# A change to a kernel

A Trainium2 kernel in Tile for eight cores. Each change is traced through the code before it is run; then its result is given, and at the end why.

## The inputs

From the reference program:

~~~python
D_MODEL = 1024
BATCH = 1
SEQ = 512
DEPTH = 2
CTX_LEN = 256
GRID_W = 64
HEAD_DIM = 64
N_Q_HEADS = 8
N_KV_HEADS = 2
Q_PER_KV = N_Q_HEADS // N_KV_HEADS
ATTN_WIDTH = N_Q_HEADS * HEAD_DIM
KV_WIDTH = N_KV_HEADS * HEAD_DIM
WINDOW = 128
Q_BLOCK = 128
ROPE_BASE = 10000.0
ROPE_PAIRS_PER_AXIS = HEAD_DIM // 4
CONV_WIDTH = 256
CONV_K = 3
SSM_WIDTH = 256
SSM_GROUP = 16
SSM_GROUPS = SSM_WIDTH // SSM_GROUP
SSM_STATE = 64
MIX_WIDTH = ATTN_WIDTH + CONV_WIDTH + SSM_WIDTH
IN_WIDTH = ATTN_WIDTH + 2 * KV_WIDTH + 3 * CONV_WIDTH + SSM_WIDTH
D_FF = 4 * D_MODEL
N_MOD = 6
EPS = 1e-6
NEG_INF = -1e30
kernel_name = 'hybrid_dit_parallel_groups'
~~~

The reference program's inputs, by name, type and shape, before any split over the cores:

~~~text
x: bfloat16 [1, 512, 1024]
c: bfloat16 [1, 1024]
ctx: bfloat16 [1, 256, 1024]
c_ctx: bfloat16 [1024]
w_ada: bfloat16 [2, 1024, 6144]
b_ada: bfloat16 [2, 6144]
norm_g: bfloat16 [2, 4, 1024]
w_in: bfloat16 [2, 1024, 1792]
conv_w: bfloat16 [2, 3, 256]
attn_sink: bfloat16 [2, 8]
ssm_lam_re: bfloat16 [2, 2, 16, 64]
ssm_lam_im: bfloat16 [2, 2, 16, 64]
ssm_log_dt: bfloat16 [2, 2, 16]
ssm_b_re: bfloat16 [2, 2, 16, 64, 16]
ssm_b_im: bfloat16 [2, 2, 16, 64, 16]
ssm_c_re: bfloat16 [2, 2, 16, 16, 64]
ssm_c_im: bfloat16 [2, 2, 16, 16, 64]
ssm_d: bfloat16 [2, 256]
w_glu: bfloat16 [2, 256, 256]
b_glu: bfloat16 [2, 256]
w_out: bfloat16 [2, 1024, 1024]
w_mlp_in: bfloat16 [2, 1024, 4096]
w_mlp_out: bfloat16 [2, 4096, 1024]
~~~

## The kernel

This version passes the check below. Parts that the changes do not touch are left out, as marked.

~~~python
import contextlib
import numpy as np
import ml_dtypes
import concourse.bass as bass
from concourse import mybir
A = mybir.AluOpType
AF = mybir.ActivationFunctionType
AX = mybir.AxisListType
BF = mybir.dt.bfloat16
F32 = mybir.dt.float32
RG = [list(range(8))]
ALL = ("core_a", "core_b", "hbm")
EPS = 1e-6
TWO_PI = 6.283184
MAGIC = 12582912.0
def input_shard_spec():
    return {
        "x": (None, ALL, None),
        "ctx": (None, ALL, None),
        "c": (None, ALL),
        "c_ctx": (ALL,),
        "w_ada": (None, ALL, None),
        "conv_w": (None, None, ALL),
        "attn_sink": (None, ALL),
        "ssm_lam_re": (None, None, ALL, None),
        "ssm_lam_im": (None, None, ALL, None),
        "ssm_log_dt": (None, None, ALL),
        "ssm_b_re": (None, None, ALL, None, None),
        "ssm_b_im": (None, None, ALL, None, None),
        "ssm_c_re": (None, None, ALL, None, None),
        "ssm_c_im": (None, None, ALL, None, None),
        "ssm_d": (None, ALL),
        "w_mlp_in": (None, None, ALL),
        "w_mlp_out": (None, ALL, None),
    }
def _constants():
    bf = ml_dtypes.bfloat16
    eye = np.eye(128, dtype=np.float32)
    out = {}
    out["ident"] = eye.astype(bf)
    a = np.arange(128)
    up = np.where(a[None, :] >= a[:, None], 0.0, -1e30)
    lo = np.where(a[None, :] <= a[:, None], 0.0, -1e30)
    out["mask"] = np.stack([up, lo], 1).astype(bf)
    perm = np.zeros((128, 128), np.float32)
    for d in range(128):
        b = d % 32
        pair = d + 16 if b < 16 else d - 16
        perm[pair, d] = 1.0
    out["perm"] = perm.astype(bf)
    t = np.arange(512)
    freqs = 10000.0 ** (-np.arange(16, dtype=np.float32) / 16)
    cos = np.zeros((128, 512), np.float32)
    sin = np.zeros((128, 512), np.float32)
    for d in range(128):
        e = d % 64
        pos = (t // 64) if e < 32 else (t % 64)
        ang = pos.astype(np.float32) * freqs[e % 16]
        cos[d] = np.cos(ang)
        sin[d] = np.sin(ang) * (-1.0 if (e % 32) < 16 else 1.0)
    out["rope"] = np.stack([cos, sin], 1).astype(bf)
    selu = np.zeros((128, 2, 240), np.float32)
    for g in range(2):
        for i in range(16):
            selu[96 + 16 * g + i, g, 112 + i] = 1.0
    out["selu"] = selu.astype(bf)
    sely = np.zeros((128, 2, 8, 32), np.float32)
    for g in range(2):
        for j in range(8):
            for i in range(16):
                sely[16 * j + i, g, j, 16 * g + i] = 1.0
    out["sely"] = sely.astype(bf)
    brev = np.zeros((128, 128), np.float32)
    for j in range(8):
        for i in range(16):
            brev[16 * (7 - j) + i, 16 * j + i] = 1.0
    out["brev"] = brev.astype(bf)
    jj = np.zeros((128, 2, 9), np.float32)
    jj[:] = np.arange(9)
    out["jpow"] = jj
    rc = np.zeros((128, 2, 96), np.float32)
    rc[:, 0, :] = np.arange(96)
    rc[:, 1, :] = 95 - np.arange(96)
    out["rotc"] = rc
    return out
def kernel(tc, ins, outs):
    nc = tc.nc
    out = outs[0]
    V, S, G, T = nc.vector, nc.scalar, nc.gpsimd, nc.tensor
    pid = nc.sync.partition_id()
    kvh = nc.sync.snap(pid >> 2)
    def tt(o, a, b, op=A.mult, eng=None):
        (eng or V).tensor_tensor(out=o, in0=a, in1=b, op=op)
    def ts(o, a, s1, op0, s2=None, op1=None, eng=None):
        if op1 is None:
            (eng or V).tensor_scalar(out=o, in0=a, scalar1=s1, scalar2=None, op0=op0)
        else:
            (eng or V).tensor_scalar(out=o, in0=a, scalar1=s1, scalar2=s2, op0=op0, op1=op1)
    def act(o, a, f, **k):
        S.activation(out=o, in_=a, func=f, **k)
    def mm(o, l, r, start, stop):
        T.matmul(out=o, lhsT=l, rhs=r, start=start, stop=stop)
    with tc.sbuf_pool(name="cst", bufs=1) as cst, tc.sbuf_pool(name="wk", bufs=1) as wk, tc.sbuf_pool(
        name="rot", bufs=2
    ) as rot, tc.psum_pool(name="ps", bufs=8) as pp, contextlib.ExitStack() as stk:
        stk.enter_context(tc.manual_schedule())
        uid = [0]
        def sb(shape, dt, name, pool=None, tag=None):
            return (pool or wk).tile(shape, dt, name=name, tag=tag or name)
        def psum(dt=F32):
            uid[0] += 1
            return pp.tile([128, 512 if dt == F32 else 1024], dt, name="ps%d" % uid[0], tag="ps")
        con = {}
        S.preload_act_table_set("natural_log_exp_and_others")
        def const(name, q=None, tl=None):
            arr = CONST[name]
            h = nc.inline_tensor(arr, name="c_" + name)
            tl = tl or sb(list(arr.shape), BF if arr.dtype != np.float32 else F32, "k_" + name, cst)
            (q or nc.sync).dma_start(out=tl[:], in_=h[:])
            con[name] = tl
            return tl
        CONST = _constants()
        def load(o, i, q=None):
            (q or nc.sync).dma_start(out=o, in_=i)
        crow = sb([2, 128], BF, "crow")
        load(crow[0:1, :], ins["c"][:, :])
        load(crow[1:2, :], ins["c_ctx"][:].unsqueeze(0))
        ident = const("ident", nc.scalar)
        wada = [[sb([128, n], BF, "wada%d_%d" % (l, i), tag="wada%d" % i) for i, n in enumerate((2048, 4096))] for l in range(2)]
        def load_ada(l, i, step=2048):
            lo, n = (0, 2048) if i == 0 else (2048, 4096)
            for q in range(0, n, step):
                load(wada[l][i][:, q : q + step], ins["w_ada"][l, :, lo + q : lo + q + step])
        load_ada(0, 0, 1024)
        xt = sb([96, 1024], BF, "xt")
        load(xt[0:64, :], ins["x"][0])
        load(xt[64:96, :], ins["ctx"][0])
        dtr = sb([4, 2], BF, "dtr")
        load(dtr[:], ins["ssm_log_dt"].rearrange("l d g -> (l d) g"), nc.scalar)
        rows2 = sb([72, 128], BF, "rows2")
        load(rows2[0:64, :], ins["norm_g"].rearrange("l i (k p) -> (l i k) p", p=128), nc.scalar)
        load(rows2[64:68, :], ins["ssm_lam_re"].rearrange("l d g n -> (l d) (g n)"), nc.scalar)
        load(rows2[68:72, :], ins["ssm_lam_im"].rearrange("l d g n -> (l d) (g n)"), nc.scalar)
        jpow = const("jpow", nc.scalar)
        rows1 = sb([96, 128], BF, "rows1")
        load(rows1[:], ins["b_ada"].rearrange("l (a b) -> (l a) b", b=128))
        win = [sb([128, 8, 320], BF, "win%d" % l) for l in range(2)]
        def load_win(l):
            wi = ins["w_in"][l].rearrange("(k p) n -> p k n", p=128)
            cols = [(192 + 32 * j, 32, pid * 32 + 768 + 256 * j) for j in range(4)]
            cols += [(0, 64, pid * 64)] + [(64 + 64 * j, 64, kvh * 64 + 512 + 128 * j) for j in range(2)]
            return [
                lambda o=o, n=n, i=i: load(win[l][:, :, o : o + n], wi[:, :, bass.ds(i, n)]) for o, n, i in cols
            ]
        winp0 = load_win(0)
        for f in winp0:
            f()
        braw = [sb([128, 4, 16], BF, "braw%d" % r) for r in range(2)]
        craw = [sb([128, 64], BF, "craw%d" % r) for r in range(2)]
        cn = ("ssm_c_re", "ssm_c_im")
        for r in range(2):
            load(craw[r][:], ins[cn[r]].rearrange("l d g i n -> (l d g i) n"))
        dr = sb([4, 16], BF, "dr")
        load(dr[:], ins["ssm_d"].rearrange("l (g i) -> (l g) i", g=2))
        cwr = sb([6, 32], BF, "cwr")
        load(cwr[:], ins["conv_w"].rearrange("l t c -> (l t) c"))
        snk = sb([1, 2], BF, "snk")
        load(snk[:], ins["attn_sink"].rearrange("l o -> o l"))
        for r, bn in enumerate(("ssm_b_re", "ssm_b_im")):
            load(braw[r][:], ins[bn].rearrange("l d g n i -> (g n) (l d) i"))
        wglu = [sb([128, 8, 256], BF, "wglu%d" % l, tag="wglu") for l in range(2)]
        bglu = [sb([128, 256], BF, "bglu%d" % l, tag="bglu") for l in range(2)]
        wout = [sb([128, 8, 1024], BF, "wout%d" % l, tag="wout") for l in range(2)]
        w1 = [sb([128, 8, 512], BF, "w1_%d" % l, tag="w1") for l in range(2)]
        w2 = [sb([128, 4, 1024], BF, "w2_%d" % l, tag="w2") for l in range(2)]
        def load_glu(l):
            load(wglu[l][96:128], ins["w_glu"][l].rearrange("(r p) n -> p r n", p=32))
            load(bglu[l][96:97, :], ins["b_glu"][l].unsqueeze(0))
        def load_out(l):
            for h in range(2):
                rs = slice(4 * h, 4 * h + 4)
                for p0, n, c0 in ((0, 64, 0), (64, 32, 512), (96, 32, 768)):
                    load(
                        wout[l][p0 : p0 + n, rs],
                        ins["w_out"][l, c0 + 4 * n * h : c0 + 4 * n * h + 4 * n, :].rearrange("(r p) n -> p r n", p=n),
                    )
        def load_mlp1(l):
            v1 = ins["w_mlp_in"][l].rearrange("(k p) n -> p k n", p=128)
            for q in range(0, 8, 2):
                load(w1[l][:, q : q + 2], v1[:, q : q + 2])
        def load_mlp2(l):
            v2 = ins["w_mlp_out"][l].rearrange("(k p) n -> p k n", p=128)
            for q in range(0, 4, 2):
                load(w2[l][:, q : q + 2], v2[:, q : q + 2])
        def gate(dst, src):
            G.tensor_copy(out=dst, in_=src)
        dtx = sb([4, 2, 64], BF, "dtx")
        G.tensor_copy(out=dtx[:], in_=dtr[:].unsqueeze(2).to_broadcast([4, 2, 64]))
        onesd = sb([128, 128], BF, "onesd")
        G.memset(onesd[:], 1.0 / 1024)
        one = sb([128, 128], BF, "one")
        G.memset(one[:], 1.0)
        nident = sb([128, 128], BF, "nident")
        G.tensor_scalar(out=nident[:], in0=ident[:], scalar1=-1.0, scalar2=None, op0=A.mult)
        epsb = sb([128, 1], F32, "epsb")
        G.memset(epsb[:], EPS)
# ... lines 207 to 214 left out
        def warm(n, rhs=None):
            p = psum()
            r = cp[:, 2].rearrange("p r j i -> p (r j i)") if rhs is None else rhs
            for q in range(n):
                mm(p[:, 0 : r.shape[-1]], onesd[:], r, True, True)
        def transpose_rows(src, n, name, dt=F32, m=128):
            p = psum(BF)
            T.transpose(out=p[0:m, 0:n], in_=src, identity=ident[0:n, 0:n])
            o = sb([m, n], dt, name)
            V.tensor_copy(out=o[:], in_=p[0:m, 0:n])
            return o
# ... lines 226 to 237 left out
        def mod_mm(l, i, now=True):
            n = 16 if i == 0 else 32
            p = psum()
            for q in range(n):
                mm(p[:, 2 * q : 2 * q + 2], wada[l][i][:, 128 * q : 128 * q + 128], csil[:], True, True)
            mine = sb([128, n * 2], F32, "modm%d%d" % (l, i))
            def out_():
                act(mine[:], p[:, 0 : 2 * n], AF.Copy)
                return mine
            return out_() if now else out_
        def mod_ag(l, i, mine):
            n = 16 if i == 0 else 32
            every = sb([128, 8, n * 2], F32, "mode%d%d" % (l, i), tag="mode%d" % i)
            with tc.collective(replica_groups=RG, shared_outs=[every[:]], sems=1, stream="mod%d%d" % (l, i)) as ccx:
                (r,) = ccx.sems
                k = ccx.remote_dma_broadcast_einops(every[:], mine[:], remote_sem=r, repeat="R p f -> S p R f")
                ccx.wait_inc(r, k, acquire=[every[:]])
            return every
        def mod_sum(l, i, every):
            m0, m1 = (0, 2) if i == 0 else (2, 6)
            n = (m1 - m0) * 8
            mv = modv[l][:, m0:m1].rearrange("p m k v -> p (m k v)")
            V.tensor_reduce(out=mv, in_=every[:].rearrange("p r f -> p f r"), axis=AX.X, op=A.add)
            mv3 = modv[l][:, m0:m1].rearrange("p m k v -> p (m k) v")
            b0 = 48 * l + 8 * m0
            tt(mv3, mv3, badd[:, b0 : b0 + n].unsqueeze(2).to_broadcast([128, n, 2]), A.add)
# ... lines 264 to 293 left out
        def reduce_turns(o, a, tmp, eng=None):
            ts(tmp, a, MAGIC, A.add, -MAGIC, A.add, eng=eng)
            tt(o, a, tmp, A.subtract, eng=eng)
# ... lines 297 to 319 left out
        def gvec(l, i):
            return r2[:, 32 * l + 8 * i : 32 * l + 8 * i + 8].unsqueeze(2).to_broadcast([128, 8, 2])
        def expand(vec, F, name, dt=BF):
            o = sb([128, 8, F], dt, name, tag=name[:-2])
            G.tensor_copy(out=o[:, :, 0:64], in_=vec[:, :, 0:1].to_broadcast([128, 8, 64]))
            if F > 64:
                G.tensor_copy(out=o[:, :, 64:96], in_=vec[:, :, 1:2].to_broadcast([128, 8, 32]))
            return o
        def scale_col(l, mi, gi, name):
            v = sb([128, 8, 2], F32, name + "v")
            V.scalar_tensor_tensor(out=v[:], in0=modv[l][:, mi], scalar=1.0, in1=gvec(l, gi), op0=A.add, op1=A.mult)
            return v
        def affine_vecs(l, mi, gi, F, name):
            shb = sb([128, 8, 2], BF, "shb" + name, tag="shb" + name[:-2])
            G.tensor_copy(out=shb[:], in_=modv[l][:, mi - 1])
            return expand(scale_col(l, mi, gi, "S" + name)[:], F, "S" + name), shb
        def gate_vec(l, mi, gi, F, name):
            v = sb([128, 8, 2], F32, name + "v")
            tt(v[:], modv[l][:, mi], gvec(l, gi))
            return expand(v[:], F, name)
        def ag_tiles(F, tag):
            return [
                sb([128, 2, 8, 2, F], BF, "ag%s0" % tag, rot, tag="ag0"),
                sb([128, 8, 4, F], BF, "ag%s1" % tag, rot, tag="ag1"),
            ]
        AGP = ((0, 2), (2, 4), (4, 8))
        def ag_piece(ag, q):
            return ag[0][:, q] if q < 2 else ag[1][:]
# ... lines 348 to 365 left out
        ag = ag_tiles(96, "x0")
        with tc.collective(replica_groups=RG, shared_outs=[t[:] for t in ag], sems=3, stream="agx0") as c:
            ns = []
            for q, (k0, k1) in enumerate(AGP):
# ... lines 370 to 378 left out
                ns.append(
                    c.remote_dma_broadcast_einops(
                        ag_piece(ag, q), a0[:, s4], remote_sem=c.sems[q], repeat="R p k f -> S p R k f"
                    )
                )
            for q in range(3):
                c.wait_inc(c.sems[q], ns[q], acquire=[ag_piece(ag, q)])
        cmat = sb([128, 2, 4, 16], F32, "cmat")
        for r in range(2):
# ... lines 388 to 390 left out
        QT = sb([128, 768], BF, "QT")
        KT = sb([128, 768], BF, "KT")
# ... lines 393 to 415 left out
        def rotation(l, eng):
            ls = slice(2 * l, 2 * l + 2)
            tt(
                rang[:, 1, ls],
                phi[:, ls].unsqueeze(2).to_broadcast([128, 2, 96]),
                rotc[:],
                eng=eng,
            )
            ts(rang[:, 0, ls], rang[:, 1, ls], 0.25, A.add, eng=eng)
            if eng is not G:
                turn(l)
        def turn(l):
            ls = slice(2 * l, 2 * l + 2)
            reduce_turns(rang[:, :, ls], rang[:, :, ls], rangt[:, :, ls])
# ... lines 430 to 480 left out
                def P(r, step):
                    v = pw[:, r, ld, :]
                    return v if step > 0 else pw[:, r, ld, ::-1]
# ... lines 484 to 493 left out
                def PB(r):
                    v = pw[:, r, ld, 0:8] if d == 1 else pw[:, r, ld, 7::-1]
                    return v.unsqueeze(2).to_broadcast([128, 8, 16])
# ... lines 497 to 511 left out
        def ssm_matrices(l):
# ... lines 513 to 541 left out
            kd = nc.dram_tensor("kd%d" % l, [64, 240], BF)
# ... lines 543 to 550 left out
        def ssm_flip(l, kmr):
            p = psum()
            mm(p[:, 0:256], brev[:], kmr[:].rearrange("p g c -> p (g c)"), True, True)
            km = sb([128, 2, 128], BF, "km%d" % l)
            act(km[:].rearrange("p g c -> p (g c)"), p[:, 0:256], AF.Copy)
            return km
# ... lines 557 to 570 left out
        def stage(parts, Gx, sc, F, tag, tiles, wn, fill=lambda: None):
# ... lines 572 to 575 left out
            def gated(q):
                tt(mg[:, 4 * q : 4 * q + 4], parts[q], Gx[:, 4 * q : 4 * q + 4, 0:F])
                if q == 0:
                    for sl in (A0, A1):
                        tt(pre[:, 0, sl], mg[:, sl], Sx[:, sl, 0:F])
                        tt(pre[:, 1, sl], h[:, sl, 0:F], Sx[:, sl, 0:F])
# ... lines 582 to 594 left out
            def upd(sl, eng=None, first=True):
                if first:
                    tt(mg[:, sl], mg[:, sl], rs[:, 0:2], eng=eng)
                tt(h[:, sl, 0:F], h[:, sl, 0:F], mg[:, sl], A.add, eng=eng)
            def scl(sl, eng=None):
                tt(a[:, sl], h[:, sl, 0:F], Sx[:, sl, 0:F], eng=eng)
            with tc.collective(
                replica_groups=RG, shared_outs=[t[:] for t in ag], sems=3, stream="ag" + tag
            ) as c:
                ns = []
                def send(q):
                    k0, k1 = AGP[q]
                    ns.append(
                        c.remote_dma_broadcast_einops(
                            ag_piece(ag, q), a[:, k0:k1], remote_sem=c.sems[q], repeat="R p k f -> S p R k f"
                        )
                    )
                def quick(sl):
                    tt(pre[:, 0, sl], pre[:, 0, sl], rs[:, 0:2])
                    tt(a[:, sl], pre[:, 0, sl], pre[:, 1, sl], A.add)
# ... lines 615 to 626 left out
                for q in range(3):
                    c.wait_inc(c.sems[q], ns[q], acquire=[ag_piece(ag, q)])
            if after:
                after()
            rn = sb([128, F], F32, "rn" + tag, tag="rn")
            def finish():
# ... lines 633 to 639 left out
                act(rn[:], rn[:], AF.Exp, scale=-0.5)
                with tc.collective(replica_groups=RG, shared_outs=[rsall[:]], sems=1, stream="rn" + tag) as c:
                    n = c.remote_dma_broadcast_einops(
                        rsall[:], rn[:], remote_sem=c.sems[0], repeat="R p f -> S p R f"
                    )
                    c.wait_inc(c.sems[0], n, acquire=[rsall[:]])
                return rsall
            return ag + [finish, bias, rn]
        def rhs_of(ag, k, lat):
            v = ag[0][:, k // 2, :, k % 2] if k < 4 else ag[1][:, :, k - 4]
            if lat:
                return v[:, :, 0:64]
            return v[:, :, 64:96] if v.shape[-1] > 64 else None
# ... lines 653 to 744 left out
        def mixer(l, ag, F, mid, late, after, post_mix=lambda m: None, mid2=lambda: None):
# ... lines 746 to 784 left out
                def shift(o, p, i, v, r0, r1, scale=None, b=None):
                    n = 512 if v == 0 else 256
                    uid[0] += 1
                    t = sb([128, 512], BF, "ev%d" % uid[0], rot, tag="ev")
                    tt(
                        t[r0:r1, 0:n].rearrange("p (s f) -> p s f", s=8),
                        p[r0:r1, 0:n].rearrange("p (s f) -> p s f", s=8),
                        rsall[r0:r1, :, 0:64] if v == 0 else rsall[r0:r1, :, 64:96],
                    )
                    kw = {} if scale is None else {"scale": scale}
                    for dst, a0, a1 in o:
                        act(dst, t[a0:a1, 0:n], AF.Identity, bias=b if b is not None else bias[a0:a1, i, v : v + 1], **kw)
# ... lines 797 to 877 left out
            def fold(i0, i1, b):
                return lambda: tt(smx[:, i0:i1, 0], smx[:, i0:i1, 0], smx[:, i0:i1, b], A.max)
# ... lines 880 to 946 left out
            graw = sb([128, 8, F], BF, "graw%d" % l, tag="graw")
            with tc.collective(replica_groups=RG, shared_outs=[graw[96:128]], sems=1, stream="g%d" % l) as c:
                n = c.remote_dma_broadcast_einops(
                    graw[96:128], gpay[:], remote_sem=c.sems[0], rearrange="R p S f -> S p R f"
                )
                c.wait_inc(c.sems[0], n, acquire=[graw[96:128]])
            after(graw)
            pT = sb([128, 7, 512], BF, "pT%d" % l, tag="hT")
# ... lines 955 to 957 left out
            def pvmm(o, lh, rh, st, sp):
                T.matmul(out=o, lhsT=lh, rhs=rh, start=st, stop=sp, skip_group_check=True)
# ... lines 960 to 966 left out
            def flush(keep):
                while len(todo) > keep:
                    todo.pop(0)()
            def glu():
                pz = psum()
                for r in range(8):
                    mm(pz[0:F, 0:256], graw[96:128, r], wglu[l][96:128, r], r == 0, False)
                mm(pz[0:F, 0:256], one[96:97, 0:F], bglu[l][96:97, :], False, True)
                def clamp():
                    zs = sb([96, 256], F32, "zs")
                    ts(zs[0:F], pz[0:F, 0:256], -43.0, A.max)
                    return zs
                return clamp
            def glu_act(zs):
                zg = sb([96, 256], BF, "zg")
                act(zs[0:F], zs[0:F], AF.Exp, scale=-1.0)
                act(zs[0:F], zs[0:F], AF.Ln, bias=oneb[0:F])
                act(zg[0:F], zs[0:F], AF.Exp, scale=-1.0)
                return zg
# ... lines 986 to 996 left out
                    def f():
                        for t, v in enumerate((0, 1, 6)):
                            mm(poc[:, 0:256], va[:, v], pcx[:, t], t == 0, t == 2)
# ... lines 1000 to 1050 left out
            warm(2)
            with tc.collective(replica_groups=RG, shared_outs=[mix[0:96]], sems=1, stream="m%d" % l) as c:
                n = c.remote_dma_broadcast_einops(
                    mix[0:96], pay[:], remote_sem=c.sems[0], rearrange="R p S f -> S p R f"
                )
                c.wait_inc(c.sems[0], n, acquire=[mix[0:96]])
            tt(
                mix[96:128],
# ... lines 1059 to 1071 left out
        def mlp(l, ag, F, mid, pre=lambda r: None, gap=lambda: None):
# ... lines 1073 to 1087 left out
                        skip_group_check=True,
                    )
            for k in range(4):
                for m in range(4):
                    up(k, m, "lc")
                if k == 1:
                    rsall = ag[2]()
                    pre(ag[4])
            bias = ag[3]
            sqs = []
            def flush_sq():
                while sqs:
                    sqs.pop(0)()
            def lat_out(m):
                rl = sb([128, 512], BF, "rl%d" % m, rot, tag="rl")
                tt(
                    rl[:].rearrange("p (s f) -> p s f", s=8),
                    pl[m][:].rearrange("p (s f) -> p s f", s=8),
                    rsall[:, :, 0:64],
                )
                flush_sq()
                act(rl[:], rl[:], AF.Relu, bias=bias[:, m, 0:1])
                if m == 1:
                    act(hT[:, m, 0:512], rl[:], AF.Square)
                else:
                    sqs.append(lambda: tt(hT[:, m, 0:512], rl[:], rl[:]))
            def ctx_out(h2):
                rl = sb([128, 2, 256], BF, "rc%d" % h2, rot, tag="ev")
                tt(
                    rl[:].rearrange("p m (s f) -> p m s f", s=8),
                    pc[h2][:].rearrange("p (m s f) -> p m s f", m=2, s=8),
                    rsall[:, :, 64:96].unsqueeze(1).to_broadcast([128, 2, 8, 32]),
                )
                for m in range(2):
                    act(rl[:, m], rl[:, m], AF.Relu, bias=bias[:, 2 * h2 + m, 1:2])
                tt(hT[:, 2 * h2 : 2 * h2 + 2, 512:768], rl[:], rl[:], eng=G)
            for m, which in ((0, "lc"), (1, "cl")) + (((2, "c"), (3, "c")) if full else ()) + ((2, "l"), (3, "l")):
                for wh in which:
                    for k in range(4, 8):
                        up(k, m, wh)
                    if wh == "l":
                        lat_out(m)
                    elif m % 2 == 1 and full:
                        ctx_out(m // 2)
            flush_sq()
            fin = mid()
            nch = 4
            src = [sb([128, 8, 2, F], BF, "rs%d_%d" % (l, q), tag="rs%d" % q) for q in range(nch)]
            rcv2 = [sb([128, 2, 8, 2, F], BF, "rr%d_%d" % (l, q), rot, tag="ag%d" % q) for q in range(2)]
            rcv = [rcv2[q // 2][:, q % 2] for q in range(nch)]
            with tc.collective(
                replica_groups=RG, shared_outs=[r[:] for r in rcv2], sems=nch, stream="rs%d" % l
            ) as c:
                for q in range(nch):
                    tiles = []
                    for m in range(2):
                        ch = 128 * (2 * q + m)
                        tiles.append((psum(), ch, m, 0, 512))
                    if full:
                        for m in range(2):
                            ch = 128 * (2 * q + m)
                            tiles.append((psum(), ch, m, 512, 768))
                    for ks in (range(3), range(3, 4)) if q == 0 else (range(4),):
                        for p, ch, m, t0, t1 in tiles:
                            for k in ks:
                                mm(p[:, 0 : t1 - t0], w2[l][:, k, ch : ch + 128], hT[:, k, t0:t1], k == 0, k == 3)
                    for p, ch, m, t0, t1 in tiles:
                        pv = p[:, 0 : t1 - t0].rearrange("p (s f) -> p s f", s=8)
                        if t0 == 0:
                            V.tensor_copy(out=src[q][:, :, m, 0:64], in_=pv)
                        else:
                            act(src[q][:, :, m, 64:96], pv, AF.Copy)
                    n = c.remote_dma_broadcast_einops(
                        rcv[q], src[q][:], remote_sem=c.sems[q], rearrange="R p S m f -> S p R m f"
                    )
                    if q == 1:
                        fin()
                for q in range(nch):
                    c.wait_inc(c.sems[q], n, acquire=[rcv[q]])
            parts_ps = [psum(), psum()]
            for q in range(nch):
                if q == nch - 2:
                    gap()
                for r in range(8):
                    mm(
                        parts_ps[q // 2][:, 2 * F * (q % 2) : 2 * F * (q % 2) + 2 * F],
                        ident[:],
                        rcv[q][:, r].rearrange("p m f -> p (m f)"),
                        r == 0,
                        r == 7,
                    )
            return [p[:, 0 : 4 * F].rearrange("p (m f) -> p m f", m=4) for p in parts_ps]
        dcol = sb([128, 4], F32, "dcol")
        def mid0():
            ssmm[0] = ssm_matrices(0)
            pdc = psum(BF)
            T.transpose(out=pdc[:, 0:4], in_=dxx[:].rearrange("p a b -> p (a b)"), identity=ident[0:4, 0:4])
            act(dcol[:], pdc[:, 0:4], AF.Copy)
            load_glu(0)
            load_out(0)
            load_ada(1, 0)
        m01 = []
        vec = {}
        def late0():
            out_ = mod_mm(0, 1, False)
            return lambda: m01.append(mod_ag(0, 1, out_()))
        def after0(graw):
            gate(wada[1][1][96:97, 0:1], graw[96:97, 0, 0:1])
            load_ada(1, 1)
            mod_sum(0, 1, m01[0])
            vec["G1"] = gate_vec(0, 2, 1, 96, "G1_0")
            vec["S2"] = affine_vecs(0, 4, 2, 96, "2_0")
            vec["G2"] = gate_vec(0, 5, 3, 96, "G2_0")
        mods = []
        def mtiles(l):
            return [lambda k, m=m: w1[l][:, k, 128 * m : 128 * m + 128] for m in range(4)]
        def fill0():
            mm_ = [mod_mm(1, i) for i in range(2)]
            return lambda: mods.extend(mod_ag(1, i, mm_[i]) for i in range(2))
        def mid02():
            turn(0)
            act(rcs[:, :, 0:2], rang[:, :, 0:2], AF.Sin, scale=TWO_PI)
        def post_mix0(mix):
            gate(w1[0][0:1, 0, 0:1], mix[0:1, 0, 0:1])
            load_mlp1(0)
            load_mlp2(0)
        parts = mixer(0, ag, 96, mid0, late0, after0, post_mix0, mid02)
        ag = stage(parts, vec["G1"], vec["S2"], 96, "m0", mtiles(0), 8, fill0)
        def pre1(rn):
            gate(wglu[1][96:97, 0, 0:1], rn[96:97, 0:1])
            load_glu(1)
            load_out(1)
            for f in load_win(1):
                f()
            S.preload_act_table_set("silu_and_others")
            rotation(1, V)
            act(rcs[:, :, 2:4], rang[:, :, 2:4], AF.Sin, scale=TWO_PI)
            S.preload_act_table_set("natural_log_exp_and_others")
            state_tables(1)
        def mid1():
            mod_sum(1, 0, mods[0])
            mod_sum(1, 1, mods[1])
            vec["S1b"] = affine_vecs(1, 1, 0, 96, "1_1")
            vec["G1b"] = gate_vec(1, 2, 1, 64, "G1_1")
            vec["S2b"] = affine_vecs(1, 4, 2, 64, "2_1")
            return nop
        nop = lambda: None
        parts = mlp(0, ag, 96, mid1, pre1)
        load_mlp1(1)
        load_mlp2(1)
        def fill1():
            ssmm[1] = ssm_matrices(1)
        xt1 = [lambda k, o=o: win[1][:, k, o : o + 128] for o in (192, 0, 64, 128)]
        ag = stage(parts, vec["G2"], vec["S1b"], 96, "x1", xt1, 6, fill1)
        G2b = gate_vec(1, 5, 3, 64, "G2_1")
        parts = mixer(1, ag, 64, nop, nop, lambda g: None)
        ag = stage(parts, vec["G1b"], vec["S2b"], 64, "m1", mtiles(1), 6)
        hbf = sb([128, 8, 64], BF, "hbf")
        hrow = sb([64, 2, 512], BF, "hrow")
        def cast():
            G.tensor_copy(out=hbf[:], in_=h[:, :, 0:64])
            return nop
        def residual_rows():
            pf = psum(BF)
            for k in range(8):
                T.transpose(out=pf[0:64, 128 * k : 128 * k + 128], in_=hbf[:, k], identity=ident[:])
            for q in range(2):
                V.tensor_copy(out=hrow[:, q], in_=pf[0:64, 512 * q : 512 * q + 512])
        parts = mlp(1, ag, 64, cast, gap=residual_rows)
        sqf = sb([128, 8, 64], BF, "sqf", tag="sq")
        mgb = sb([128, 8, 64], BF, "mgb", tag="a")
        fin = sb([64, 2, 512], BF, "fin")
        pfs = [psum(BF), psum(BF)]
        for q in range(2):
            k4 = slice(4 * q, 4 * q + 4)
            act(sqf[:, k4], parts[q], AF.Square)
            tt(mgb[:, k4], parts[q], G2b[:, k4, 0:64])
        pst = psum()
        for q in range(2):
            for k in range(4 * q, 4 * q + 4):
                mm(pst[0:64, 0:1], sqf[:, k], onesd[:, 0:1], k == 0, k == 7)
            if q == 0:
                for k in range(4):
                    T.transpose(out=pfs[0][0:64, 128 * k : 128 * k + 128], in_=mgb[:, k], identity=ident[:])
        for k in range(4):
            T.transpose(out=pfs[1][0:64, 128 * k : 128 * k + 128], in_=mgb[:, 4 + k], identity=ident[:])
        rsc = sb([64, 2], F32, "rsc")
        act(rsc[:, 0:1], pst[0:64, 0:1], AF.Ln, bias=epsb[0:64])
        act(rsc[:, 1:2], rsc[:, 0:1], AF.Exp, scale=-0.5)
        allf = [sb([64, 8, 512], BF, "allf%d" % q, tag=("wout", "w1")[q]) for q in range(2)]
        with tc.collective(replica_groups=RG, shared_outs=[f[:] for f in allf], sems=2, stream="out") as c:
            for q in range(2):
                V.scalar_tensor_tensor(
                    out=fin[:, q],
                    in0=pfs[q][0:64, 0:512],
                    scalar=rsc[:, 1:2],
                    in1=hrow[:, q],
                    op0=A.mult,
                    op1=A.add,
                )
                n = c.remote_dma_broadcast_einops(
                    allf[q][:], fin[:, q], remote_sem=c.sems[q], repeat="R p f -> S p R f"
                )
            for q in range(2):
                c.wait_inc(c.sems[q], n, acquire=[allf[q][:]])
        for q in range(2):
            nc.sync.dma_start(
                out=out[0].rearrange("(r p) n -> p r n", p=64)[:, :, 512 * q : 512 * q + 512], in_=allf[q][:]
            )
~~~

## The check

Each version is built for the chip and then run in the instruction-level simulator with its race detector on. The run must end, and the outputs must be finite and agree with the reference within bounds. A version can fail by a data race, a semaphore race, a deadlock, NaN or inf, wrong values, a read of memory that it has not written, or a refusal by the build. The simulator fills memory that was never written with NaN and refuses most reads of bytes that still belong to an earlier tile. Tile gives a tile its slot at its first write; tiles of one tag take their slots in the order in which the code first writes them, while other ready work may be reordered; a deadlock over slots is found when the kernel is built.

## Change 1, to the kernel above

~~~diff
--- before.py
+++ after.py
@@ -3,6 +3,7 @@
 import ml_dtypes
 import concourse.bass as bass
 from concourse import mybir
+from concourse.libnrt import PhysicalAddress, get_dma_mask_from_physical, logical_to_physical_core_id
 A = mybir.AluOpType
 AF = mybir.ActivationFunctionType
 AX = mybir.AxisListType
@@ -1285,12 +1286,28 @@
                     op0=A.mult,
                     op1=A.add,
                 )
-                n = c.remote_dma_broadcast_einops(
-                    allf[q][:], fin[:, q], remote_sem=c.sems[q], repeat="R p f -> S p R f"
-                )
+            for arm in tc.SwitchCoreId([mybir.EngineType.Pool]):
+                r = arm.logical % 8
+                src = int(arm) % 128
+                chip = [
+                    logical_to_physical_core_id(arm.logical - r + i, arm.node_id_4, trn_type="TRN2") for i in range(8)
+                ]
+                pa = PhysicalAddress.from_phys(chip[0])
+                for q in range(2):
+                    c.remote_dma(
+                        allf[q][:, r],
+                        fin[:, q],
+                        remote_sem=c.sems[q],
+                        pid=pa.pnc,
+                        routing_id=pa.rid,
+                        dma_engine_mask=get_dma_mask_from_physical(src, chip[0]),
+                    )
+                if r == 0:
+                    n = sum(bin(get_dma_mask_from_physical(p, chip[0])).count("1") for p in chip)
+                    for q in range(2):
+                        c.wait_inc(c.sems[q], n, acquire=[allf[q][:]])
+        with tc.If(pid == 0):
             for q in range(2):
-                c.wait_inc(c.sems[q], n, acquire=[allf[q][:]])
-        for q in range(2):
-            nc.sync.dma_start(
-                out=out[0].rearrange("(r p) n -> p r n", p=64)[:, :, 512 * q : 512 * q + 512], in_=allf[q][:]
-            )
+                nc.sync.dma_start(
+                    out=out[0].rearrange("(r p) n -> p r n", p=64)[:, :, 512 * q : 512 * q + 512], in_=allf[q][:]
+                )
~~~

### Trace

1. The diff, hunk by hunk.
   - Import: `PhysicalAddress`, `get_dma_mask_from_physical` and `logical_to_physical_core_id` enter. No buffer is touched.
   - Loop `for q in range(2)` over `V.scalar_tensor_tensor`: its broadcast into `allf[q]` goes. `fin[:, q]` is still written.
   - New `for arm in tc.SwitchCoreId([mybir.EngineType.Pool])`: two `c.remote_dma` per arm from `fin[:, q]` into `allf[q][:, r]`, with semaphores `c.sems[0..1]`.
   - The waits move under `if r == 0`, with `n` computed from masks.
   - The two output DMAs move under `tc.If(pid == 0)`.
   - No pool tag, PSUM bank or tile shape changes.

2. Shapes. `allf[q]` is [64, 8, 512], so `allf[q][:, r]` is [64, 512]. `fin` is [64, 2, 512], so `fin[:, q]` is [64, 512]. Both are BF, so no cast occurs. Each row is 1024 bytes on 64 partitions. For r = 0 the destination columns are 0..511 of the flattened row; for r = 3 they are 1536..2047; for r = 7, 3584..4095. Eight senders fill exactly 8 x 512 and no two overlap.

3. Target core. With eight cores, `arm.logical - r + i` gives ids 0..7 in the arms of those eight cores: r = 3 gives 3 - 3 + i. Each of these arms builds the same eight-entry `chip`, and `pa` comes from `chip[0]`. So all eight cores send to the core whose logical rank is 0. Rank 0 also sends to itself, filling block 0; the old broadcast put every core's row in block R, its own included. The later read takes all eight blocks, and all are supplied.

4. Could the row order differ from the old one? The old form was `repeat="R p f -> S p R f"`, which puts sender R at index R of the middle dimension. The new form puts sender r there, with `r = arm.logical % 8`. The output view `"(r p) n -> p r n"`, p=64, sends block r to rows 64r..64r+63. Inputs are sharded by the same rank, and `pid` is used as 0..7 in `pid * 32 + 768`. Block order holds if logical rank and partition id agree; the names give no sign of a different order.

5. Semaphore counts. Core 0 waits for `n`, the sum over p in `chip` of the bits of `get_dma_mask_from_physical(p, chip[0])`. Each sender passes `get_dma_mask_from_physical(src, chip[0])` with `src = int(arm) % 128`. If the arm's value is the physical id, sender i contributes the bits of the mask with p = chip[i], which is the same term of the sum. The Trainium skill states, for DMA completion, that each participating engine's last descriptor makes a strongly ordered +1 after that engine's data. A count of mask bits therefore matches eight completions if every masked engine posts one. The two semaphores are separate for q = 0 and q = 1, so increments of one chunk cannot satisfy the wait of the other.

6. Could cores 1..7 hang or leave something pending? Their arms hold no `wait_inc`, and nobody sends to them. Core 0 waits only in its own arm, after issuing both of its sends: `if r == 0` follows the `for q` loop. Its self-send is therefore in flight before the wait, and the other arms issue theirs without needing core 0 to pass. No printed wait forms a circle.

7. When may remote writes land in core 0's `allf`? The collective still declares `shared_outs=[f[:] for f in allf]` on all of `RG`, so the handover of those bytes stays with the same collective. `allf` uses the tags "wout" and "w1", whose last tiles `wout[1]` and `w1[1]` are read in the second layer before this point. The slot sizes are 8 x 1024 x 2 = 16384 bytes and 8 x 512 x 2 = 8192 bytes. Each `allf` tile needs 8 x 512 x 2 = 8192 bytes, so both fit.

8. Is `fin` ready at the sends? Both `scalar_tensor_tensor` instructions precede the switch in the code. They write `fin[:, 0]` and `fin[:, 1]` on VectorE, and the sends read the same tile by name. The read is a tracked cross-engine dependency, drawn from the tile's access history. Losing the old interleaving of compute q = 1 with send q = 0 costs time only. `fin` is written nowhere later.

9. Output DMAs on core 0. They read `allf[q][:]` on the sync queue, while the wait sits on the Pool engine inside an arm. The wait carries `acquire=[allf[q][:]]`, which records the access on the tile; the sync read names the same tile and follows it. `pid` comes from `nc.sync.partition_id()`, and the conditional body contains only sync DMAs. The operands are SBUF to DRAM, a legal HWDGE store.

10. Names. `r` and `src` are reused inside the final loop. `src` in `mlp` is local to that function; `n` is assigned under `r == 0` directly before its use. The outer name `out` is untouched. The loop order `chip`, then `pa`, then `mask` defines each before use.

11. What of `out` on cores 1..7? Before, every core executed the two stores and filled the whole of its `out`. Now `with tc.If(pid == 0)` skips them on seven cores, so their `out` is written by nothing in this kernel. If the check compares every core's copy, those hold NaN fill. If it takes one copy of a result identical on all cores, core 0's is complete. No output layout is printed: `input_shard_spec` covers inputs only. The old stores placed identical full results on each core, which makes a single copy sufficient for a reference comparison. The Trainium skill does not say which copy is read. This cannot be closed from the lines.

12. The engine masks. A mask is chosen per source and destination pair, and the self-send's mask is computed by the same call with equal arguments on both sides of the count, so the sum and the send agree. The 64-partition outer dimension divides by 1, 2, 4, 8 and 16.

13. Weighing. Addresses, block order, wait counts, slot sizes and the data dependencies on `fin` and `allf` line up. The riskiest access is the reduced store under `tc.If(pid == 0)`; on core 0 it reads bytes covered by `c.wait_inc(c.sems[q], n, acquire=[allf[q][:]])`. The remaining danger is NaN in the unwritten copies on cores 1..7, should they be compared. The forecast is a narrow pass, with that outcome as the main alternative.

Verdict before the run: it passes the check (chance of passing: 54 in 100).

### Result

The version passed the check.

## Why change 1 passed

A near version read memory that it had not written, or went out of bounds:

~~~text
concourse.bass_interp.WorkerFailure: Worker process crashed during simulation: 2 (exit code 1), 3 (exit code 1), 4 (exit code 1), 5 (exit code 1), 6 (exit code 1), 7 (exit code 1), 8 (exit code 1)
Worker 2 raised RuntimeError: Attempt to read data for sbuf tensor allf0_2377 (id: 274) accessed memory that's potentially conflicting with
- wout1_163 (line 110, id: 31)
(The other workers' errors are in this exception's `raised`, and on stderr.)
~~~

From that version to this one:

~~~diff
--- before.py
+++ after.py
@@ -1307,6 +1307,7 @@
                     for q in range(2):
                         c.wait_inc(c.sems[q], n, acquire=[allf[q][:]])
-        for q in range(2):
-            nc.sync.dma_start(
-                out=out[0].rearrange("(r p) n -> p r n", p=64)[:, :, 512 * q : 512 * q + 512], in_=allf[q][:]
-            )
+        with tc.If(pid == 0):
+            for q in range(2):
+                nc.sync.dma_start(
+                    out=out[0].rearrange("(r p) n -> p r n", p=64)[:, :, 512 * q : 512 * q + 512], in_=allf[q][:]
+                )
~~~

The change is most exposed at the final stores. Only the core with r == 0 declares a count, in `c.wait_inc(c.sems[q], n, acquire=[allf[q][:]])`, and every push goes to `chip[0]`, so on the other seven cores nothing ever lands in `allf`. Those cores must not read it.

`with tc.If(pid == 0):` keeps that right: the stores that read `allf[q][:]` run on one core only. The settled rule on collectives is that the declaration holds no engine by default; that core's later accesses to the acquired buffer wait for the count. An access after the arms join waits for the largest count over the arms, and the join pads the other arms up to it, so the other seven cores would not be held and would read without any data. On core 0 the stores are such accesses, and n sums the mask bits of all eight senders, itself included, so all eight blocks are in place.

The near version lacks only this guard. Its message names workers 2 to 8 and not worker 1, which fits seven cores without data. Worker 2 stops on a read of `allf0` that conflicts with `wout1`: `allf[0]` takes the tag "wout", and with no write there the bytes still belong to `wout[1]`. The rule that decides is the checker's refusal to read another tile's bytes, given by the message. The pass also shows that seven unwritten `out` copies do not fail the check.

The trace in hindsight. The forecast was right. Step 11 decided it, finding that the guard leaves seven outputs unwritten, and the result settles its doubt: the check accepts that. The trace took the guard mainly as a danger to `out` and did not say that it prevents seven cores from reading stale `wout[1]` bytes, although step 7 had the tag.

Step 6, "Core 0 waits only in its own arm", is false: `wait_inc` executes nothing by default, and the later stores wait. Step 9, "the wait sits on the Pool engine inside an arm", is false for the same reason; its dependency through `acquire=` stands. Step 7's 16384, 8192 and 8192 bytes recount correctly. Step 5's mask count rests on unprinted helpers, which the pass supports. Step 10 lists a name `mask` that the change never defines: the mask is computed inside the call, in `dma_engine_mask=get_dma_mask_from_physical(src, chip[0])`; nothing turns on it.

To carry over. When a broadcast becomes a gather to one core, check that every later read of the receive buffer is limited to that core, since elsewhere nothing lands in it; here its slot still holds the earlier tile of that tag.
